# A change to a kernel

A Trainium2 kernel in Tile. Each change is traced through the code before it is run; then its result is given, and at the end why.

## The inputs

From the reference program:

~~~python
D_MODEL = 1024
BATCH = 1
SEQ = 256
DEPTH = 2
CTX_LEN = 256
GRID_W = 64
HEAD_DIM = 64
ROPE_BASE = 10000.0
EPS = 1e-6
CHUNK = 128
D_RET = D_MODEL // 2
D_MLSTM = D_MODEL // 2
H_RET = D_RET // HEAD_DIM
H_MLSTM = D_MLSTM // HEAD_DIM
CONV_W = 3
AB_IN = 4 * D_RET + 4 * D_MLSTM + 4 * H_MLSTM
AB_SPLITS = tuple(int(s) for s in np.cumsum([D_RET] * 4 + [D_MLSTM] * 4))
H_ATTN = D_MODEL // HEAD_DIM
H_KV = 4
GQA_G = H_ATTN // H_KV
WINDOW = 128
BLK = 128
ATTN_IN = D_MODEL + 2 * H_KV * HEAD_DIM
D_FF = ((8 * D_MODEL // 3 + 255) // 256) * 256
N_MIXERS = 2
N_LAYERS_A = (DEPTH + 1) // 2
N_LAYERS_B = DEPTH // 2
N_MOD = 6
MLA_HEADS = 16
Q_LORA = 512
KV_LORA = 256
QK_NOPE = 64
QK_ROPE = 32
V_HEAD = 64
ROPE_THETA = 10000.0
Q_BLOCK = 128
MASK_VALUE = -1e30
GDN_HEADS = 8
GDN_DK = 128
GDN_DV = 128
CONV_K = 4
CHUNK_2 = 64
D_FF_2 = 2816
N_EXPERTS = 8
TOP_K = 2
D_FF_EXPERT = 1408
MLA_IN = Q_LORA + KV_LORA + QK_ROPE
_drawn_inputs = setup_inputs
def setup_inputs(seed=0):
    out = dict(first_inputs(seed))
    for name, value in second_inputs(seed + 1).items():
        if name != "x":
            out[name + "_2"] = value
    return out
def setup_inputs(seed=0):
    import zlib
    import numpy as np
    out = dict(_drawn_inputs(seed))
    spreads = {}
    factors = {'norm_w': 3.653,
     'ret_norm_w': 6.27,
     'mlstm_conv_b': 8.0,
     'mlstm_norm_w': 8.0,
     'attn_q_norm_w': 8.0,
     'attn_k_norm_w': 8.0,
     'attn_sink': 8.0,
     'norm_mix_2': 2.932,
     'mla_q_norm_2': 7.936,
     'mla_kv_norm_2': 3.218,
     'gdn_out_norm_2': 10.787,
     'norm_ffn_2': 8.0}
    for name, (base, spread) in spreads.items():
        noise = np.random.default_rng([zlib.crc32(name.encode()), seed]).standard_normal(out[name].shape)
        drawn = base * np.exp(spread * noise) if base else spread * noise
        out[name] = __import__('jax').numpy.asarray(drawn.astype(out[name].dtype))
    for name, factor in factors.items():
        out[name] = (out[name] * factor).astype(out[name].dtype)
    return out
~~~

## The kernel

This version passes the check below. Parts that the changes do not touch are left out, as marked.

~~~python
import itertools
import math
from contextlib import ExitStack
import numpy as np
import concourse.bass as bass
import concourse.tile as tile
from concourse import mybir
F32 = mybir.dt.float32
FR = mybir.dt.float32r
I32 = mybir.dt.int32
U32 = mybir.dt.uint32
AF = mybir.ActivationFunctionType
# ... lines 13 to 15 left out
P = 128
D = 1024
# ... lines 18 to 138 left out
def weight_order(where, part):
    n = lambda pack: range(len(where[pack]))
    down = lambda pack: [(pack, i, where[pack][i][1] // D) for i in n(pack)]
    up = lambda pack, k=4: [(pack, i, k) for i in n(pack)]
# ... lines 143 to 164 left out
def host_consts():
# ... lines 166 to 173 left out
    inv = (f(10000.0) ** (-np.arange(16, dtype=f) / f(16))).astype(f)
# ... lines 175 to 230 left out
class Route:
# ... lines 232 to 269 left out
        vec = k.nc.vector
# ... lines 271 to 275 left out
        vec.scalar_tensor_tensor(out=lg, in0=self.logits[b], scalar=self.job.r[b], in1=self.br, op0=ALU.mult, op1=ALU.add)
# ... lines 277 to 285 left out
        vec.tensor_tensor(out=sel[:, b], in0=one1, in1=one2, op=ALU.add)
        self.two[b] = one1, one2, m1, m2
    def soften(self, b):
        k = self.k
        gp = k.nc.gpsimd
        one1, one2, m1, m2 = self.two[b]
        w1, w2 = k.tiny(1), k.tiny(1)
        gp.tensor_tensor(out=w2, in0=m2, in1=m1, op=ALU.subtract)
        gp.tensor_tensor(out=w2, in0=k.e, in1=w2, op=ALU.pow)
        gp.tensor_scalar(w1, w2, 1.0, None, ALU.add)
        gp.tensor_tensor(out=w1, in0=w1, in1=k.minus, op=ALU.pow)
        gp.tensor_tensor(out=w2, in0=w2, in1=w1, op=ALU.mult)
        gp.tensor_scalar(one1, one1, w1, None, ALU.mult)
        gp.tensor_scalar(one2, one2, w2, None, ALU.mult)
        gp.tensor_tensor(out=self.wt[:, b], in0=one1, in1=one2, op=ALU.add)
# ... lines 301 to 335 left out
        vec, pe = k.nc.vector, k.nc.tensor
# ... lines 337 to 341 left out
        vec.tensor_reduce(out=cnt, in_=pn, axis=AX.X, op=ALU.max)
# ... lines 343 to 356 left out
        self.hi, self.lo, self.f, self.room = [None] * n, [None] * n, {}, None
# ... lines 358 to 396 left out
class Kern:
# ... lines 398 to 421 left out
    def t(self, pool, shape, tag, dt=F32, bufs=1):
        return pool.tile(shape, dt, tag=tag, name=self.uid(tag), bufs=bufs)
# ... lines 424 to 437 left out
    def col(self, name, i=0, n=1):
        g, at, _ = self.where["cols"][name]
        return self.grp[g][:, at + i:at + i + n]
    def raw(self, pack, i, c0, c1):
        o, w = self.where[pack][i]
        if self.loan and self.at + len(self.ready) >= self.loan[0]:
            t = self.loan.pop()()
# ... lines 445 to 451 left out
    def split(self, src, hi, lo):
        self.first = self.nc.scalar.copy(hi, src)
        return self.nc.vector.tensor_tensor(out=lo, in0=src, in1=hi.bitcast(F32), op=ALU.subtract)
    def wk(self, pack, i, k, lo=0, hi=None):
        n = self.where[pack][i][1] // k
        step = max(1, 1024 // n)
        for k0 in range(lo, hi or k, step):
# ... lines 459 to 461 left out
            now = self.ready.pop(0)
            for c in range(now[0].shape[1] // n):
                yield [z[:, c * n:c * n + n] for z in now]
    def ahead(self, n):
        while len(self.ready) < n and self.at + len(self.ready) < len(self.order):
# ... lines 467 to 473 left out
            lo = self.t(pool, [P, 1024], "wlo", FR, bufs=bufs)[:, :w]
            self.split(r, hi, lo)
            self.ready.append((hi, lo))
    def take(self, ws):
        self.look = 0
        ws = list(ws)
# ... lines 480 to 486 left out
    def fill(self, n=1):
        for _ in range(n):
            while self.filler:
                try:
                    self.loaded = next(self.filler[0])
                    if not self.loaded:
                        break
                except StopIteration:
                    self.filler.pop(0)
    def prefill(self):
        if self.filler and self.filler[0] in self.adas and not self.loaded:
            self.loaded = next(self.filler[0], None)
    def fill_all(self):
        while self.filler:
            self.fill()
    def pipe(self, gens, lag=1, fill=0, newest=False, side=(), until=1000, last=iter(())):
        gens, live, r = list(gens), [], 0
        while gens or live:
            if gens and r % lag == 0:
                live.append(gens.pop(0))
            elif not gens:
                next(last, None)
            for g in (reversed(list(live)) if newest else list(live)):
                try:
                    next(g)
                except StopIteration:
                    live.remove(g)
            while side and next(side[0], 1):
                side.pop(0)
            if r < until or not gens:
                self.fill(fill)
# ... lines 518 to 524 left out
        vec = self.nc.gpsimd
# ... lines 526 to 548 left out
    def head_r(self, xs, H, dim, mult, eps):
        n = len(xs)
        v = self.tiny(n * H)
        for i, x in enumerate(xs):
            sq = self.w512(H * dim).rearrange("p (h e) -> p h e", h=H)
            self.nc.scalar.activation(sq, x, AF.Square)
            self.nc.vector.tensor_reduce(out=v[:, H * i:H * i + H], in_=sq, axis=AX.X, op=ALU.add)
# ... lines 556 to 559 left out
        vec = self.nc.vector
        c = _log1p_coeffs()
        vec.tensor_scalar(p, e, c[-1], c[-2], ALU.mult, ALU.add)
        vec.tensor_tensor(out=p, in0=p, in1=e, op=ALU.mult)
# ... lines 564 to 591 left out
    def mod(self, l, pieces, m, *a):
        g = (self.ada if l else self.ada0)(l, pieces, m, *a)
        self.adas.append(g)
        self.filler.append(g)
    def ada0(self, l, halves, m, eager=False):
        nc = self.nc
        late = None
        for pc, h in halves:
# ... lines 600 to 622 left out
            if gate:
                t = self.w512()
                nc.scalar.copy(t, pa)
# ... lines 626 to 628 left out
            else:
                acc = two[:, 0].bitcast(F32)
                nc.scalar.copy(acc, pa)
# ... lines 632 to 638 left out
    def ada(self, l, pieces, m):
        nc = self.nc
        cs = [self.t(self.small, [P, 2, 512], "acc").rearrange("p a n -> p (a n)")]
        if l == 1:
            cs.append(self.t(self.gate, [P, D], "g", bufs=4))
# ... lines 644 to 670 left out
    def gates(self, m):
        nc = self.nc
        for pc in (2, 5):
            hi, lo = (self.t(self.small, [P, 8], z, FR) for z in ("ghi", "glo"))
            self.split(m[pc][:, :, 0], hi, lo)
            g = m[pc, 0] = self.t(self.gate, [P, D], "g", bufs=4)
            for h in range(2):
                pg = self.ps()
                for j in range(4):
                    k = 4 * h + j
                    for z in (hi, lo):
                        nc.tensor.matmul(pg[:, P * j:P * j + P], z[:, k:k + 1].to_broadcast([P, P]), self.idr,
                                         start=j == 0 and z is hi, stop=j == 3 and z is lo)
                nc.scalar.copy(g[:, 512 * h:512 * h + 512], pg)
                yield
    def ada_out(self, pc, h, acc, m):
        nc = self.nc
        if pc in (2, 5):
            for v in range(2):
# ... lines 690 to 692 left out
                nc.scalar.copy(m[pc, v][:, 512 * h:512 * h + 512], pg)
# ... lines 694 to 706 left out
    def parts(self):
        if not self.hl:
            self.hl = [self.t(self.hp, [P, 2, 8, P], n, FR) for n in ("hi", "lo")]
        return self.hl
    def norm_h(self, job):
        job.tiles = self.parts()
        for z, t in zip((job.hi, job.lo), job.tiles):
# ... lines 714 to 717 left out
    def xT(self, s, g, A, B, v, hi=None, lo=None):
# ... lines 719 to 724 left out
        for j in range(4):
            c = 4 * g + j
            a, bb = A[:, c, v:v + 1], B[:, c, v:v + 1]
            if j % 2:
                nc.scalar.activation(f[:, j], pt[:, P * j:P * j + P], AF.Identity, bias=bb, scale=a)
                if hi is not None:
                    last = self.split(f[:, j - 1:j + 1], hi[:, c - 1:c + 1], lo[:, c - 1:c + 1])
# ... lines 732 to 743 left out
    def lead(self, a, pack, begun, pool=None):
# ... lines 745 to 747 left out
        begun += [[], ws, [[self.ps() for _ in range(2)]]]
        for k in range(8 - TAIL):
            look, self.look = self.look, LOOK if pool else 0
            begun[0].append(next(ws))
# ... lines 752 to 754 left out
    def down(self, a, KC, pack, gate, job, early, pool, first=None, begun=None):
# ... lines 756 to 758 left out
        else:
            acc = [[self.ps() for _ in range(2)]]
            kn = [w // D for _, w in self.where[pack]]
            ws = (w for i, n in enumerate(kn) for w in self.wk(pack, i, n))
        acc.append([self.ps() for _ in range(2)])
# ... lines 764 to 769 left out
        else:
            for k in range(KC - TAIL):
                w = next(ws)
# ... lines 773 to 776 left out
                if k in AF2:
                    self.fill()
            self.fill_all()
        last = list(enumerate(self.take(ws), KC - TAIL))
# ... lines 781 to 799 left out
    def ffn(self, mods, pack, job, nxt):
        nc = self.nc
        with ExitStack() as es:
            pool = self.pool(es, "ffn")
            job.pool = pool
            h = job.hi, job.lo
# ... lines 806 to 816 left out
            a = [self.w512(256) for _ in range(2)]
# ... lines 818 to 820 left out
            for j in range(2, 22):
# ... lines 822 to 832 left out
                if j % 5:
                    self.fill()
            job = self.norm(2, nxt[1], nxt[0])
            self.norm_h(job)
            self.down([[z[:, b] for b in range(2)] for z in (ahi, alo)], 22, pack + "_out", mods[5, 0], job, {(1, 21): lambda: job.run(0, job.DONE)}, pool)
            return job
    def proj(self, h, pack, i0, n, blks, job=None, fill=0):
        acc = [self.ps()[:, :n] for _ in blks]
        ws = (w for i in range(2) for w in self.wk(pack, i0 + i, 4))
        mm = lambda a, b, k, w: self.mm3(a, [z[b][:, k] for z in h], w, k == 0, k == 7)
        if job:
            ws = self.take(ws)
            if fill:
                self.prefill()
            for a, b in zip(acc, blks):
                job.run(b, job.DONE)
                if b == 1:
                    self.fill(fill)
# ... lines 851 to 857 left out
    def ffn0(self, mods, job, nxt):
# ... lines 859 to 861 left out
        with ExitStack() as es:
# ... lines 863 to 865 left out
            for fh in range(2):
                for j in range(11 * fh, 11 * fh + 11):
                    if j < len(job.begun):
                        acc = self.ffn0_feat(j, 1, job.begun[j])
                    else:
                        acc = [self.ps() for _ in range(2)]
# ... lines 872 to 879 left out
                    self.fill()
                for n in range(2):
                    acc = [self.ps() for _ in range(4)]
                    ws = (w for i, (_, kn) in enumerate(FF0_SPLITS) for w in self.wk("ffn0_out", i_out + i, kn))
# ... lines 884 to 886 left out
                    for k in range(4 if fh and n else 11):
                        w = next(ws)
                        for b in range(4):
                            mm(b, k, w)
                        if k % 3 == 2:
                            self.fill()
# ... lines 893 to 902 left out
    def ffn0_feat(self, j, half, begun=None):
        acc, ws = begun or ([self.ps() for _ in range(2)], self.take(self.wk("ffn0_in", j, 8)))
# ... lines 905 to 910 left out
    def ffn0_begin(self, job):
        job.begun = []
        for j in range(2):
            job.begun.append(self.ffn0_feat(j, 0))
            if j == 0:
                job.run(3, job.DONE)
    def mixer0(self, mods):
        nc = self.nc
        vec, act, pe = nc.vector, nc.scalar, nc.tensor
        names = (("x", 0), ("x", 1), ("ctx", 0), ("ctx", 1))
        with ExitStack() as es:
# ... lines 922 to 926 left out
            with ExitStack() as es2:
                hp = self.pool(es2, "l0h")
                hi = self.t(hp, [P, 8, 512], "h_hi", FR)
                lo = self.t(hp, [P, 8, 512], "h_lo", FR)
# ... lines 931 to 935 left out
                self.fill()
# ... lines 937 to 941 left out
                for b, x in enumerate(xn):
                    vec.tensor_scalar(x, x, self.rms(x, D, junk[:, b % 2]), None, ALU.mult)
                    for g in range(2):
# ... lines 945 to 948 left out
                        (vec.tensor_copy if g else act.copy)(xT[:, 4 * g:4 * g + 4, P * b:P * b + P], pt)
                self.fill()
                def modulate(cs):
                    A, B = mods[1], mods[0]
                    for c in cs:
# ... lines 954 to 957 left out
                        self.split(f, hi[:, c], lo[:, c])
                modulate(range(4))
                begun = []
                for i in range(FIRST):
                    self.look = int(i < FIRST - 1)
                    with self.tc.issue_after(self.moded.ins) if i else ExitStack():
                        begun.append([acc for _, acc in self.feat((hi, lo), AB_ORDER[i], None, 0, 4, {2: self.fill_all} if i == 2 else {})])
                    if i < 2:
                        self.fill()
# ... lines 967 to 970 left out
                with ExitStack() as es3:
                    gates = self.retention((hi, lo), keep, qkv, self.pool(es3, "l0r"), gt, mix[0], begun)
                with ExitStack() as es3:
                    rows = self.mlstm_rows(*gates, keep, self.pool(es3, "l0g"))
                    q, k, v = self.mlstm_in((hi, lo), qkv, rows[-1])
            with ExitStack() as es2:
# ... lines 977 to 980 left out
                part = lambda m, hg: self.mixer0_part(m, hg, mix, gt, keep, oh, ol)
                self.mod(0, both(2, 4, 3, 5), mods)
                side = [part(0, 0), part(0, 1)]
                with ExitStack() as es3:
                    self.mlstm(q, k, v, rows, mix[1], self.pool(es3, "l0m"), side, lambda: side.append(part(1, 0)))
# ... lines 986 to 994 left out
                return self.mixer0_out(mods, oh, ol, itertools.chain(*side, part(1, 1)), room)
    def norm4(self, A, B, room):
        job = self.norm(4, A, B)
        for b in range(4):
            job.hi[b], job.lo[b] = (z[:, :, P * b:P * b + P] for z in self.h4)
# ... lines 1000 to 1011 left out
    def feat(self, h, i, acc=None, lo=0, hi=8, side={}):
        acc = acc or [self.ps() for _ in range(2)]
        for k, w in enumerate(self.wk("ab_in", i, 8, lo, hi), lo):
            side.get(k, int)()
# ... lines 1016 to 1018 left out
    def tok_v(self, h, base, dst):
        h = [[z[:, :, P * b:P * b + P] for b in range(4)] for z in h]
        for b, acc in enumerate(self.proj(h, "ab_in", base, 512, range(4))):
            self.nc.scalar.copy(dst[:, b, :, 0:64], acc.rearrange("p (h e) -> p h e", h=8))
    def stack(self, qk, i, room, kl):
# ... lines 1024 to 1027 left out
        for z, src in ((q2, q), (k2, k)):
            nc.scalar.copy(z[own], src)
        nc.vector.tensor_tensor(out=q2[other], in0=q, in1=q2[own].bitcast(F32), op=ALU.subtract)
        nc.scalar.copy(k2[other], k)
# ... lines 1032 to 1037 left out
    def retention(self, h, keep, qkv, hp, gt, mix, begun):
        nc = self.nc
        vec, act, pe = nc.vector, nc.scalar, nc.tensor
# ... lines 1041 to 1049 left out
        for name, base in (("q", 0), ("k", 2)):
            dst = self.t(qkv, [P, 4, 512], name)
            qk.append(dst)
            for j in range(2):
                i = base + j
                for u, acc in self.feat(h, i, begun[i], 4) if i < FIRST else self.feat(h, i):
                    d = dst[:, 2 * j + u]
                    act.copy(d, acc)
                    turned.append(lambda d=d: turn(d))
                    if len(turned) > 2:
                        turned.pop(0)()
# ... lines 1061 to 1065 left out
        def tables(hd):
            lgf, lgb = self.col("lg", hd), self.col("lg", 8 + hd)
            T = self.t(hp, [P, 2, 384], "rT", bufs=2)
# ... lines 1069 to 1082 left out
        def pair(pr):
            kl = self.t(hp, [P, 512], "kl", FR, bufs=2)
            room = [self.t(self.gate, [P, 2, 512], "g", FR, bufs=4) for _ in range(2)]
            st = []
            for i in range(2):
# ... lines 1088 to 1091 left out
                near = self.t(hp, [P, 512], "rst", bufs=4)
                far = self.t(self.wp, [P, 1024], "raw", bufs=RAW_BUFS)
                st.append([near[:, :256], near[:, 256:], far[:, :512], far[:, 512:]])
# ... lines 1095 to 1115 left out
            act.copy(o, pO)
# ... lines 1117 to 1120 left out
            act.copy(mix[:, :, 2 * pr:2 * pr + 2].rearrange("p b h e -> p b (h e)"), pt)
# ... lines 1122 to 1133 left out
        self.filler.append(others())
        self.pipe((pair(pr) for pr in range(4)), lag=1, fill=2, newest=True)
# ... lines 1136 to 1143 left out
    def mlstm_in(self, h, qkv, turn):
        vec, act = self.nc.vector, self.nc.scalar
        qk = []
        for ci, name in enumerate(("q", "k")):
            dst = self.t(qkv, [P, 4, 512], name)
            qk.append(dst)
# ... lines 1150 to 1167 left out
    def mlstm_rows(self, gi, gf, keep, gp):
        nc = self.nc
        vec, act, pe = nc.vector, nc.scalar, nc.tensor
        row = lambda tag: self.t(gp, [64, 512], tag)
# ... lines 1172 to 1175 left out
        vec.scalar_tensor_tensor(out=gf, in0=gf, scalar=0.0, in1=l1p, op0=ALU.min, op1=ALU.subtract)
# ... lines 1177 to 1180 left out
        def scan(dst, d0, d1, op0, op1):
            f = lambda z, s: z[0:8, s]
            L, C = slice(0, 256), slice(256, 512)
            vec.tensor_tensor_scan(out=f(dst, C), data0=f(d0, C), data1=f(d1, C), initial=0.0, op0=op0, op1=op1)
            vec.tensor_tensor_scan(out=f(dst, L), data0=f(d0, L), data1=f(d1, L), initial=dst[0:8, 511:512],
# ... lines 1186 to 1190 left out
        vec.tensor_tensor(out=a_, in0=gi, in1=b_, op=ALU.subtract)
        scan(mx, a_, a_, ALU.max, ALU.max)
        m_ = row("ge")
        vec.tensor_tensor(out=m_, in0=b_, in1=mx, op=ALU.add)
# ... lines 1195 to 1198 left out
        def turn():
            for src, dst in ((a_, aT), (m_, eT)):
# ... lines 1201 to 1203 left out
                if src is a_:
                    act.copy(dst, pt)
# ... lines 1206 to 1209 left out
    def mlstm(self, q_, k_, mv, rows, mix, mp, side, half):
        nc = self.nc
        vec, act, pe, gp = nc.vector, nc.scalar, nc.tensor, nc.gpsimd
        mxh, mxl, aT, eT, nT, _ = rows
# ... lines 1214 to 1218 left out
        def weights(hd, dr):
# ... lines 1220 to 1227 left out
            for s in ORDER[dr]:
                for lo, hi in PIECES[dr][s]:
                    act.activation(W[:, at:at + hi - lo], pM[:, lo:hi], AF.Exp, bias=aT[:, s, rw:rw + 1], scale=-1.0)
                    out.append((at, s, lo, hi))
                    at += hi - lo
# ... lines 1233 to 1237 left out
            gp.affine_select(out=own, in_=own, pattern=[[0, 4], [sg, P]], compare_op=ALU.is_ge, fill=0.0,
                             base=0, channel_multiplier=-sg)
            yield W, out
        def weigh(W, pieces, p01, pS):
            blk = {(b, b): P * b for b in range(4)}
            for at, s, lo, hi in pieces:
                w = W[:, at:at + hi - lo]
                vec.scalar_tensor_tensor(out=w, in0=pS[s][:, lo:hi], scalar=0.125, in1=w, op0=ALU.mult, op1=ALU.mult)
                for b in range(lo // P, hi // P):
                    blk[s, b] = at + P * b - lo
# ... lines 1248 to 1279 left out
        for r in range(10):
# ... lines 1281 to 1283 left out
            for w in new:
                next(w)
            for dr in range(2):
                if new:
                    W.setdefault(r, []).append(next(new[dr]))
# ... lines 1289 to 1292 left out
            for _ in range(2):
                while side and next(side[0], 1):
                    side.pop(0)
            if r in MF:
                self.fill()
    def mixer0_part(self, m, hg, mix, gt, keep, oh, ol):
        nc = self.nc
        x4 = mix[m][:, :, 4 * hg:4 * hg + 4]
        v = self.tiny(16)
        v4 = v.rearrange("p (b h) -> p b h", b=4)
        for u in (slice(0, 2), slice(2, 4)):
            sq = self.w512().rearrange("p (b h e) -> p b h e", b=2, h=4)
            nc.scalar.activation(sq, x4[:, u], AF.Square)
            nc.vector.tensor_reduce(out=v4[:, u], in_=sq, axis=AX.X, op=ALU.add)
# ... lines 1307 to 1313 left out
        for cc in (2 * hg, 2 * hg + 1):
# ... lines 1315 to 1325 left out
    def mixer0_out(self, mods, oh, ol, side, room):
        next(side, None)
        xs = [self.x[:, 0], self.x[:, 1], self.cx[:, 0], self.cx[:, 1]]
        for n in range(2):
            acc = [self.ps() for _ in range(4)]
# ... lines 1331 to 1335 left out
            for k, w in enumerate(ws):
                for b in range(4):
                    mm(b, k, w)
                    next(side, None)
                if k == 4:
                    for _ in side:
                        pass
# ... lines 1343 to 1349 left out
    def attn1(self, mods, job):
        nc = self.nc
        vec, act, pe, gp = nc.vector, nc.scalar, nc.tensor, nc.gpsimd
        with ExitStack() as es:
# ... lines 1354 to 1359 left out
            def tables():
                cos, sin = (self.col(n, 0, 64).rearrange("p (b j) -> p b j", b=2) for n in ("cos_tok", "sin_tok"))
                for name, scale in (("qn", 0.125), ("kn", 1.0)):
                    C = self.t(pool, [P, 2, 2, 32], "C" + name)
# ... lines 1364 to 1370 left out
            def rope(x, out, name, b, H):
                C, S = tab[name]
# ... lines 1373 to 1378 left out
            h = job.hi, job.lo
# ... lines 1380 to 1382 left out
            hp, kp = self.pool(es2, "ath"), self.pool(es3, "atk")
            qT = self.t(pool, [P, 16, 256], "qT", FR)
            kT, kl = (self.t(pool, [P, 4, 512], n, FR) for n in ("kT", "kl"))
            def keys():
# ... lines 1387 to 1389 left out
                for b in range(4):
                    act.copy(v[:, b], accs[b][:, 256:])
                k3 = [z[:, :256].rearrange("p (h e) -> p h e", h=4) for z in accs]
                r = [z for u in range(2) for z in self.head_r(k3[2 * u:2 * u + 2], 4, 64, 1.0 / 64, EPS)]
                for b in range(4):
                    kn = self.w512(256).rearrange("p (h e) -> p h e", h=4)
                    vec.tensor_tensor(out=kn, in0=k3[b], in1=r[b].unsqueeze(2).to_broadcast([P, 4, 64]), op=ALU.mult)
                    kd.append(self.t(kp, [P, 4, 2, 64], "kd", bufs=4))
# ... lines 1398 to 1402 left out
                    act.copy(kd[b][:, :, 1], kd[b][:, :, 0])
# ... lines 1404 to 1409 left out
            def queries(n):
# ... lines 1411 to 1414 left out
                qs = [self.t(hp, [P, 8, 2, 64], "qn", FR, bufs=2) for _ in range(2)]
# ... lines 1416 to 1421 left out
                for b in range(2):
                    for g in range(2):
# ... lines 1424 to 1427 left out
                        act.copy(qT[:, 8 * n + 4 * g:8 * n + 4 * g + 4, P * b:P * b + P], pt)
            first, q0, q1 = keys(), queries(0), queries(1)
            next(first)
            self.fill()
            next(q0)
            next(first, None)
            es3.close()
            self.fill()
            next(q1)
            next(q0, None)
            self.fill()
            self.h4s.close()
            self.hp = self.pool(self.es, "hp", right=False)
# ... lines 1441 to 1443 left out
            act.copy(mask, self.col("win_mask", 0, 256))
            nsink = self.t(pool, [P, 16], "nsink")
            gp.tensor_scalar(nsink, self.col("sink", 0, 16), -1.0, None, ALU.mult)
            def unit(b, pr, e, g2, PT, po):
# ... lines 1448 to 1451 left out
                for i in range(2):
# ... lines 1453 to 1457 left out
                    vec.tensor_reduce(out=mx[:, i:i + 1], in_=z, axis=AX.X, op=ALU.max)
                    pS.append(z)
# ... lines 1460 to 1464 left out
                for i in range(2):
                    p = self.t(pool, [P, 512], "pexp", bufs=4)
                    act.activation(p, pS[i], AF.Exp, bias=mx[:, i:i + 1], scale=r[:, i:i + 1], accum_out=den[:, i:i + 1])
                    px.append(p)
# ... lines 1469 to 1475 left out
                for i in range(2):
# ... lines 1477 to 1479 left out
                    act.copy(PT[:, :, 2 * g2 + i], pt)
# ... lines 1481 to 1483 left out
                if e == 0:
                    po.append(self.ps())
# ... lines 1486 to 1501 left out
            self.pipe(units(), fill=1, newest=True, side=[q1], last=lead)
            for _ in lead:
                pass
# ... lines 1505 to 1508 left out
            self.down(a, 8, "attn_out", mods[2, 0], job, {(1, 4): lambda: job.run(0, job.DONE)}, self.pool(es, "wx"), None, begun)
            self.tmp = self.small, 4
            return job
    def mla(self, mods, job):
        nc = self.nc
        vec, act, pe, gp = nc.vector, nc.scalar, nc.tensor, nc.gpsimd
        H = 16
        scale = 96 ** -0.5
        with ExitStack() as es:
# ... lines 1518 to 1522 left out
            C = self.t(pool, [P, 2, 2, 16], "C")
# ... lines 1524 to 1556 left out
            hp = self.pool(es3, "mlah")
            job.room = lambda b: self.t(hp, [P, H, 96], "cat0").rearrange("p h e -> p (h e)")[:, :D]
            h = job.hi, job.lo
            def latent(i0, dim, n, w, out):
# ... lines 1561 to 1565 left out
                for b in range(2):
                    if n > dim:
                        act.copy(kr[:, b], acc[b][:, dim:])
# ... lines 1569 to 1571 left out
                    ss.append(s)
# ... lines 1573 to 1584 left out
            kr = self.t(hp, [P, 2, 32], "kr")
            kvl, ql = ([self.t(hp, [P, kc, 256], f"l{kc}{i}", FR) for i in range(2)] for kc in (2, 4))
            cat = [self.t(hp, [P, H, 96], f"cat{b}") for b in range(2)]
            def cat_T(b, dst):
                for g in range(4):
# ... lines 1590 to 1592 left out
                    act.copy(dst[:, 4 * g:4 * g + 4, P * b:P * b + P], pt[0:96])
                    yield
            self.pipe([latent(0, 256, 288, "mla_kvn", kvl), latent(2, 512, 512, "mla_qn", ql)], fill=1, newest=True)
            def kv_up(n):
                w = list(self.wk("mla_kvb", n, 2))
                for b in range(2):
                    for hf in range(2):
# ... lines 1600 to 1603 left out
                        if n == 0:
                            act.copy(cat[b][:, 8 * hf:8 * hf + 8, 0:64], acc.rearrange("p (h e) -> p h e", h=8))
                        else:
                            done = act.copy(v[:, b, 512 * hf:512 * hf + 512], acc)
                if n:
                    self.table(AF.Exp, done)
                if n == 0:
                    for b in range(2):
                        rk = self.t(hp, [P, 32], "rk", bufs=2)
                        rope(kr[:, b:b + 1], b, 1, rk.unsqueeze(1))
                        gp.tensor_copy(cat[b][:, :, 64:96], rk.unsqueeze(1).to_broadcast([P, H, 32]))
                yield
                if n == 0:
                    for b in range(2):
                        for _ in cat_T(b, kT):
                            pass
            self.pipe([kv_up(0), kv_up(1)], fill=1, newest=True)
            cat = [self.t(hp, [P, H, 96], f"cat{b}") for b in range(2)]
            for n in range(3):
                w = list(self.wk("mla_qb", n, 4))
                for b in range(2):
# ... lines 1625 to 1627 left out
                    act.copy(cat[b].rearrange("p h e -> p (h e)")[:, 512 * n:512 * n + 512], acc)
            for b in range(2):
                rope(cat[b][:, :, 64:96], b, H, cat[b][:, :, 64:96])
            self.fill()
            for _ in cat_T(0, qT):
                pass
            oh, ol = self.parts()
            mask = self.t(hp, [P, P], "mask", FR)
            act.copy(mask, self.col("causal", 0, P))
            room = lambda n, tag: self.t(hp, [P, n, 512], tag)
            pexp, pT = ([t[:, i] for t in z for i in range(t.shape[1])] for z in (
                [room(2, f"l4{i}") for i in range(2)], [room(3, "cat0"), room(1, "l20")]))
            def unit(b, c):
# ... lines 1641 to 1647 left out
                vec.tensor_reduce(out=mx, in_=pS, axis=AX.X, op=ALU.max)
# ... lines 1649 to 1664 left out
                act.copy(PT, pt)
# ... lines 1666 to 1675 left out
            self.pipe((unit(b, c) for b in range(2) for c in range(8)), fill=1, newest=True,
                      side=[cat_T(1, qT)], last=lead)
            for _ in lead:
                pass
# ... lines 1680 to 1683 left out
            self.down(a, 8, "mla_out", mods[2, 0], job, {(1, 4): lambda: job.run(0, job.DONE)}, self.pool(es, "wx"), None, begun)
            self.tmp = self.small, 4
            return job
    def gdn(self, mods, job):
        nc = self.nc
        vec, act, pe, gp = nc.vector, nc.scalar, nc.tensor, nc.gpsimd
        H = 8
        with ExitStack() as es:
# ... lines 1692 to 1699 left out
            kt, vb, kT = (self.t(pool, [P, 2, H, P], n) for n in ("kt", "vb", "kT"))
            kqT = self.t(pool, [P, H, 2, 2, P], "kqT")
            LS = self.t(pool, [P, 2, H, 2, P], "LS")
            groups = [(b, h0) for h0 in (0, 4) for b in range(2)]
            bc4 = lambda z: z.unsqueeze(2).to_broadcast([P, 4, P])
            bcm = lambda z: z.unsqueeze(1).to_broadcast([P, 4, P])
            h4of = lambda pt: pt.rearrange("p (h t) -> p h t", h=4)
            def four(f, h0):
                p = h4of(self.ps())
# ... lines 1709 to 1715 stand in the diff
                pg = h4of(self.ps())
                for i in range(4):
                    pe.matmul(pg[:, i], g[:, b, h0 + i:h0 + i + 1].to_broadcast([P, P]), tri, start=True, stop=True)
                for i in range(4):
                    hd = h0 + i
                    vec.tensor_scalar(LS[:, b, hd, 1], pg[:, i], gc[:, b, hd:hd + 1], 0.0, ALU.subtract, ALU.min)
            def small(b, h0):
                t = kqT[:, h0:h0 + 4, b, 0]
                return t[:, :, :64], t[:, :, 64:], wide[:, b, h0:h0 + 4]
            def within(b, h0):
                h4 = slice(h0, h0 + 4)
                L = LS[:, b, h4, 0]
                pp = four(lambda h: (kT[:, b, h], kqT[:, h, b, 0]), h0)
                vec.tensor_tensor(out=L, in0=pp, in1=LS[:, b, h4, 1], op=ALU.mult)
                bc = lambda name: self.col(name, 0, 64).unsqueeze(1).to_broadcast([P, 4, 64])
                x, z, _ = small(b, h0)
                for s in (up, down):
                    gp.tensor_tensor(out=z[s], in0=L[s, :, s], in1=bc("lvl1T")[s], op=ALU.mult)
                vec.tensor_tensor(out=z, in0=bc("ident64"), in1=z, op=ALU.subtract)
                vec.transpose(out=x, in_=z)
            def attend(b, h0):
                S = LS[:, b, h0:h0 + 4, 1]
                pp = four(lambda h: (kT[:, b, h], kqT[:, h, b, 1]), h0)
                vec.tensor_tensor(out=S, in0=pp, in1=S, op=ALU.mult)
            def blocks(f):
                p = h4of(self.ps())[:, :, :32]
                for q in (up, down):
# ... lines 1743 to 1745 left out
            def level(lv, b, h0):
                s = 2 << lv
                x, z, w = small(b, h0)
                L = LS[:, b, h0:h0 + 4, 0]
                first = lambda t: t.rearrange("p h (n u s) -> p h n u s", u=2, s=s)[:, :, :, 0]
                half = lambda t: t.rearrange("p h (n s) -> p h n s", s=s)
                if lv < 5:
                    act.activation(w, blocks(lambda i, q: (L[q, i, q], first(x)[q, i])), AF.Copy, scale=-1.0)
                    yield
                    p = blocks(lambda i, q: (z[q, i], w[q, i]))
                if lv < 4:
                    mask = self.col("lvl", 32 * lv, 32).unsqueeze(1).to_broadcast([P, 4, 32])
                    vec.copy_predicated(first(x), half(mask).bitcast(I32), half(p))
                    yield
                    vec.transpose(out=z, in_=x)
                elif lv == 4:
                    pz = h4of(self.ps())[:, :, :32]
                    for q in (0, 64):
                        for i in range(4):
                            pe.matmul(pz[q:q + 32, i], w[q:q + 64, i], z[q:q + 64, i, 32:], start=True, stop=True)
# ... lines 1766 to 1776 stand in the diff
                    act.activation(w, p[down], AF.Copy, scale=-1.0)
                    yield
# ... lines 1779 to 1792 stand in the diff
                Dt = LS[:, :, :, 1].rearrange("p b h t -> p (b h) t")
# ... lines 1794 to 1807 stand in the diff
                h = job.hi, job.lo
                h2 = job.tiles
                ab = self.t(hp, [P, 2, 2, H], "ab")
                zo = 0
                for n, z0 in enumerate((696, 0, 348)):
                    zn = (328, 348, 348)[n]
                    w = self.where["gdn_z"][2 * n][1] // 4
                    for b, acc in enumerate(self.proj(h, "gdn_z", 2 * n, w, range(2), job if n == 0 else None)):
                        act.activation(sz[:, b, z0:z0 + zn], acc[:, :zn], AF.Silu)
                        if n == 0:
                            act.copy(ab[:, b], acc[:, zn:zn + 16].rearrange("p (a h) -> p a h", a=2))
                act.activation(beta, ab[:, :, 0], AF.Sigmoid)
                a, e, l = (self.t(hp, [P, 2, H], n) for n in ("ga", "ge", "gl"))
# ... lines 1821 to 1827 left out
                act.activation(ea, self.col("a_log", 0, H), AF.Exp)
                vec.scalar_tensor_tensor(out=g, in0=a, scalar=-1.0, in1=bc(ea), op0=ALU.mult, op1=ALU.mult)
                pc = self.ps()[:, :32].rearrange("p (a b h) -> p a b h", a=2, b=2)
                for b in range(2):
                    pe.matmul(pc[:, 0, b], tri, g[:, b], start=True, stop=True)
                    pe.matmul(pc[:, 1, b], ones, g[:, b], start=True, stop=True)
                vec.tensor_copy(gc, pc[:, 0])
                vec.tensor_tensor(out=ek, in0=pc[:, 1], in1=gc, op=ALU.subtract)
                act.activation(ek, ek, AF.Exp)
# ... lines 1837 to 1842 stand in the diff
                        accs = [self.ps()[:, :256] for _ in range(2)]
                        for k, w in enumerate(self.wk("gdn_in", i, 8)):
# ... lines 1845 to 1850 stand in the diff
                            cw = lambda tap: self.col("gconv_w", 24 * tap + c)
                            y = self.t(hp, [P, 256], "cv", bufs=2)
                            act.activation(y, acc, AF.Copy, scale=cw(3))
                            for sh in (1, 2, 3):
                                vec.scalar_tensor_tensor(out=y[:, sh:], in0=acc[:, :256 - sh], scalar=cw(3 - sh),
                                                         in1=y[:, sh:], op0=ALU.mult, op1=ALU.add)
                            f = self.t(hp, [P, 256], "fT", bufs=6)
                            act.activation(f, y, AF.Silu)
                            fT.append(f)
                        yield
                    h4 = slice(4 * hg, 4 * hg + 4)
                    back, keys = [], []
                    for b in range(2):
# ... lines 1864 to 1866 left out
                        if typ == 2:
# ... lines 1868 to 1870 left out
                        if typ == 1:
                            vec.tensor_tensor(out=kt[:, b, h4], in0=pt, in1=bc4(r), op=ALU.mult)
                            kb = h4of(self.t(hp, [P, 512], "kb", bufs=2))
                            gp.tensor_tensor(out=kb, in0=kt[:, b, h4], in1=bc4(beta[:, b, h4]), op=ALU.mult)
                            back += [(kt[:, b, h4], kT[:, b, h4]), (kb, kqT[:, h4, b, 0])]
                            keys.append((b, h4))
                        else:
                            vec.tensor_scalar(r, r, P ** -0.5, None, ALU.mult)
                            q = h4of(self.t(hp, [P, 512], "kb", bufs=2))
                            vec.tensor_tensor(out=q, in0=pt, in1=bc4(r), op=ALU.mult)
                            back.append((q, kqT[:, h4, b, 1]))
                    yield
                    for src, dst in back:
                        pt = h4of(self.ps())
                        for i in range(4):
                            pe.transpose(pt[:, i], src[:, i], self.ident)
# ... lines 1887 to 1907 stand in the diff
            wT = {h0: X[1, h0] for h0 in (0, 4)}
            def solve(b, h0):
                h4 = slice(h0, h0 + 4)
                z = Z[b, h0]
                act.copy(vb[:, b, h4], four(lambda h: (z[:, h - h0], vb[:, b, h]), h0))
                if b:
                    act.copy(wT[h0], four(lambda h: (kt[:, b, h], z[:, h - h0]), h0))
            def first(h0):
                h4 = slice(h0, h0 + 4)
                act.copy(S1[:, h4], four(lambda h: (kt[:, 0, h], vb[:, 0, h]), h0))
                vec.tensor_copy(o[0, h0], four(lambda h: (LS[:, 0, h, 1], vb[:, 0, h]), h0))
            def second():
# ... lines 1920 to 1926 left out
                for h0, h4 in halves:
                    po = four(lambda h: (LS[:, 1, h, 1], vb[:, 1, h]), h0)
                    vec.tensor_tensor(out=o[1, h0], in0=o[1, h0], in1=po, op=ALU.add)
            def scaled(b):
                rs = self.head_r([o[b, 0], o[b, 4]], 4, P, 1.0 / P, EPS)
                for h0, r in zip((0, 4), rs):
                    z = h4of(sz[:, b, P * h0:P * h0 + 512])
                    gp.tensor_tensor(out=z, in0=z, in1=bc4(r), op=ALU.mult)
# ... lines 1935 to 1943 left out
            for b, h0 in sorted(groups):
# ... lines 1945 to 1958 left out
            for _ in self.lead(a, "gdn_out", begun, wx):
                pass
            self.down(a, 8, "gdn_out", mods[2, 0], job,
# ... lines 1962 to 1977 left out
    def experts(self, rnd, mods, route, pool):
        nc = self.nc
        vec, act, pe, gp = nc.vector, nc.scalar, nc.tensor, nc.gpsimd
# ... lines 1981 to 1987 left out
        def flush():
            while late:
                late.pop(0)()
        def gather(pr, steps=None):
# ... lines 1992 to 2016 left out
            if steps:
                px = [bank() for _ in range(4)]
# ... lines 2019 to 2037 left out
            for i in range(2):
# ... lines 2039 to 2043 left out
                act.copy(GT, pt[:, :256])
# ... lines 2045 to 2048 left out
                act.copy(ws, pw)
                back.append((GT, ws))
        def expert(e):
# ... lines 2052 to 2060 left out
            for j in range(6):
# ... lines 2062 to 2071 left out
                late.append(lambda j=j, a=a, cn=n // 256: turn(j, a, cn))
                self.fill()
            acc = [self.ps() for _ in range(2)]
            kn = [w // D for _, w in self.where[f"moe_out{e}"]]
# ... lines 2076 to 2088 left out
            def scatter():
# ... lines 2090 to 2095 left out
                for b in range(2):
                    for hf in range(2):
# ... lines 2098 to 2101 left out
                        self.resid(self.x[:, b], gate, hf, po, None if e == 7 else gp)
# ... lines 2103 to 2107 left out
            if e % 2:
                late.append(scatter)
        got, ys = {}, {}
        self.filler.append(gather(0, steps))
        while 0 not in got:
            self.fill()
        for e in range(8):
            if e % 2 == 0 and e < 6:
                self.filler.append(gather(e // 2 + 1))
# ... lines 2117 to 2122 left out
    def final(self, y, fn):
        job = self.norm(2, None, None)
        def half(b, h):
# ... lines 2126 to 2128 left out
            last = eng.tensor_tensor(out=y[:, b, s], in0=self.x[:, b, s], in1=fn[:, s], op=ALU.mult)
# ... lines 2130 to 2142 left out
    def main(self, out):
# ... lines 2144 to 2148 left out
        for l, mixer in enumerate((self.mixer0, self.attn1, self.mla, self.gdn)):
            job = mixer(m, job) if l else mixer(m)
            self.fill_all()
            if l < 3:
# ... lines 2153 to 2156 left out
                self.filler.append(self.gates(m))
# ... lines 2158 to 2172 left out
~~~

## The check

Each version is built for the chip and then run in the instruction-level simulator with its race detector on. The run must end, and the outputs must be finite and agree with the reference within bounds. A version can fail by a data race, a semaphore race, a deadlock, NaN or inf, wrong values, a read of memory that it has not written, or a refusal by the build. The simulator fills memory that was never written with NaN and refuses most reads of bytes that still belong to an earlier tile. Tile gives a tile its slot at its first write; tiles of one tag take their slots in the order in which the code first writes them, while other ready work may be reordered; a deadlock over slots is found when the kernel is built.

## Change 1, to the kernel above

~~~diff
--- before.py
+++ after.py
@@ -1709,7 +1709,6 @@
                 for i in range(4):
                     pe.matmul(p[:, i], *f(h0 + i), start=True, stop=True)
                 return p
-            Z, X = {}, {}
             up, down = slice(0, 64), slice(64, P)
             wide = self.t(pool, [P, 2, H, 32], "wide")
             def decay(b, h0):
@@ -1766,11 +1765,8 @@
                     vec.tensor_copy(x[32:64, :, :32], p[32:64])
                     for q in (0, 64):
                         vec.tensor_copy(z[q:q + 32, :, 32:], pz[q:q + 32])
-                    yield
-                    act.copy(Z[b, h0][up, :, up], z[up])
-                    vec.tensor_copy(Z[b, h0][down, :, down], z[down])
                 else:
-                    w = X[b, h0][down, :, :64]
+                    w = L[down, :, up]
                     p = h4of(self.ps())[:, :, :64]
                     for i in range(4):
                         pe.matmul(p[down, i], L[up, i, down], x[up, i], start=True, stop=True)
@@ -1779,14 +1775,11 @@
                     p = h4of(self.ps())[:, :, :64]
                     for i in range(4):
                         pe.matmul(p[up, i], w[:, i], z[down, i], start=True, stop=True)
-                    vec.tensor_copy(Z[b, h0][up, :, down], p[up])
-            def levels(lv):
-                live = [level(lv, b, h0) for b, h0 in groups]
-                while live:
-                    for g_ in list(live):
-                        if next(g_, 1):
-                            live.remove(g_)
-            def inverse():
+                    vec.tensor_copy(L[up, :, down], p[up])
+                    gp.memset(w, 0.0)
+                    act.copy(L[up, :, up], z[up])
+                    vec.tensor_copy(L[down, :, down], z[down])
+            def decays():
                 for b, h0 in groups:
                     decay(b, h0)
                     yield
@@ -1794,14 +1787,23 @@
                 act.activation(Dt, Dt, AF.Exp)
                 gp.affine_select(out=Dt, in_=Dt, pattern=[[0, 16], [1, P]], compare_op=ALU.is_ge, fill=0.0, base=0,
                                  channel_multiplier=-1)
-                for b, h0 in groups:
+            def inverse(h0):
+                for b in range(2):
                     within(b, h0)
-                    if b:
-                        yield
-                        yield
-                for lv in range(4):
-                    levels(lv)
                     yield
+                for lv in range(6):
+                    live = [level(lv, b, h0) for b in range(2)]
+                    while live:
+                        for g_ in list(live):
+                            if next(g_, 1):
+                                live.remove(g_)
+                            yield
+            running = []
+            def drip():
+                if running:
+                    r_ = running.pop(0)
+                    if not next(r_, 1):
+                        running.append(r_)
             with ExitStack() as es2:
                 hp = self.pool(es2, "gdh")
                 job.room = lambda b: kt[:, 0].rearrange("p h t -> p (h t)")
@@ -1837,6 +1839,8 @@
                 act.activation(egc, gc, AF.Exp)
                 vec.tensor_tensor(out=be, in0=beta, in1=egc, op=ALU.mult)
                 def feats(typ, hg):
+                    if typ == 2:
+                        running.append(inverse(4 * hg))
                     fT = []
                     for j in range(2):
                         i = 4 * typ + 2 * hg + j
@@ -1845,6 +1849,7 @@
                             for u in range(2):
                                 self.mm3(accs[u], [z[:, P * u:P * u + P] for z in w], [z[:, :, k] for z in h2],
                                          k == 0, k == 7)
+                            drip()
                         for u in range(2):
                             acc = accs[u]
                             c = 2 * i + u
@@ -1887,21 +1892,17 @@
                         act.copy(dst, pt)
                     for b, h4 in keys:
                         gp.tensor_tensor(out=kt[:, b, h4], in0=kt[:, b, h4], in1=bc4((ek, be)[b][:, b, h4]), op=ALU.mult)
-                inv = inverse()
                 self.pipe((feats(typ, hg) for typ in (1, 2, 0) for hg in range(2)), lag=2, fill=1, until=8, newest=True,
-                          side=[inv])
-                for _ in inv:
-                    pass
+                          side=[decays()])
+            while running:
+                drip()
+            for b, h0 in groups:
+                attend(b, h0)
+            self.fill()
             self.hl = None
-            Zt, Xt = (self.t(self.hp, [P, 2, 8, P], n) for n in ("lo", "hi"))
-            gp.memset(Zt[down, :, :, up], 0.0)
-            for b, h0 in groups:
-                Z[b, h0], X[b, h0] = Zt[:, b, h0:h0 + 4], Xt[:, b, h0:h0 + 4]
-            for lv in (4, 5):
-                levels(lv)
-                for b in range(2):
-                    attend(b, 4 * (lv - 4))
-                self.fill()
+            Xt = self.t(self.hp, [P, 2, 8, P], "hi")
+            X = {(b, h0): Xt[:, b, h0:h0 + 4] for b, h0 in groups}
+            Z = {(b, h0): LS[:, b, h0:h0 + 4, 0] for b, h0 in groups}
             pool = self.pool(gd2, "gd3")
             S1 = self.t(pool, [P, H, P], "S1")
             o = {(b, h0): self.t(pool, [P, 4, P], "o", bufs=2) if b else X[b, h0] for b, h0 in groups}
~~~

### Trace

1. The diff, in order.
 - The empty `Z, X = {}, {}` goes; both names are bound later.
 - `level`, lv 4: loses a `yield` and the copies of `z` into Z.
 - `level`, lv 5: `w` moves from the "hi" tile to `L[down, :, up]`. The result goes to `L[up, :, down]`, `w` is zeroed by `gp.memset`, and `z` is copied into the diagonal blocks of `L`.
 - `levels` goes. `inverse` splits into `decays()` (decay, Exp and `affine_select` on `LS[..., 1]`) and `inverse(h0)` (`within`, then six levels for b = 0, 1). `running` and `drip` are new.
 - `feats`: typ 2 appends `inverse(4 * hg)` to `running`, and every k of the weight loop calls `drip()`.
 - `pipe` gets `side=[decays()]`. After it come a drain of `running`, four `attend`s and one `fill`.
 - The "lo" tile is no longer taken here; Z becomes a view of LS plane 0.

2. Lv 5, in-place use of `L`. Does anything overwrite bytes still wanted? The first matmul reads `L[up, i, down]` and `x[up, i]`, and its result goes to `w` on partitions 64-127, columns 0-63. The second reads `w` and `z[down, i]`, then `L[up, :, down]` is written from `p[up]`, then `w` is zeroed. Each reader is traced before its overwriter, and Tile derives the semaphores for WAR and RAW from the access patterns. The diagonal blocks are overwritten last, after the earlier levels have read them. All four blocks of `L` are thereby defined: inverse, inverse, product and zero. This closes.

3. Operand legality. `gp.memset(w, 0.0)` targets SBUF; the Trainium skill only forbids GpSimd on PSUM. The scalar and vector copies at partition starts 0 and 64 go from SBUF or PSUM to SBUF. Matmul operands keep both sides on the same 64 partitions. This closes.

4. Lv 4 without the `yield`. The writes to `z[q:q + 32, :, 32:]` are followed by the end of the generator, and `next(g_, 1)` returns 1, so it is removed from `live`. Lv 5 then reads `z` as a later instruction. This closes.

5. PSUM slots. `accs` holds two tiles across the eight k trips, and both are first written at k = 0, before the first `drip()`. A drip takes at most two more tiles (`p`, and `pz` at lv 4), each read out by an instruction traced in the same step. The allocation lines are left out, but no printed line makes an evacuation depend on a later tile of the tag. No cycle is found.

6. Order of `running` against the keys. The generators are (1,0), (1,1), (2,0), (2,1), (0,0), (0,1), called A to F. With `lag=2` they start at r = 0, 2, 4, 6, 8, 10. Each has one `yield` per j (two) and one before the `back` loop, so it runs for four rounds. A: r0 j=0, r1 j=1, r2 forms `back`, r3 writes `kT` and `kqT` for heads 0-3. C starts at r4, after that. B finishes at r5 and D starts at r6. So `kT` and `kqT[..., 0]` are traced before `inverse(0)` and `inverse(4)` read them. This closes.

7. Order of `running` against the decay plane. `within` runs `vec.tensor_tensor(out=L, in0=pp, in1=LS[:, b, h4, 1], op=ALU.mult)`, which needs plane 1 after Exp and the causal select. Is that traced before the first `within`?
 - In `pipe` the loop `for g in ...: next(g)` comes first in a round, and `while side and next(side[0], 1): side.pop(0)` comes after it.
 - A `yield` makes `next` return None, which stops the while, so `decays` gets one step per round.
 - r0: `decay(0,0)`. r1: `decay(1,0)`. r2: `decay(0,4)`. r3: `decay(1,4)`, suspended at the fourth `yield`.
 - r4: C is appended, and with `newest=True` it advances first. It runs `running.append(inverse(0))`, then the k loop with eight drips before its first `yield`.
 - First drip: `within(0, 0)`. Second drip: `within(1, 0)`. Only after C and then B have advanced does the fifth step of `decays` trace `act.activation(Dt, Dt, AF.Exp)` and `gp.affine_select`.

8. Could the scheduler put the Exp in front? The Exp writes bytes that `within` reads and is traced after it, so Tile records a WAR dependency and keeps the read first. The bytes come from `vec.tensor_scalar(LS[:, b, hd, 1], ..., ALU.subtract, ALU.min)`: written, finite and ordered. No race and no unwritten read results; the operand is simply the earlier value.

9. Did the old form have this order? In the old `inverse`, Exp, `affine_select` and `within(0,0)` stood in one generator, in that sequence, in its fifth step at the end of r4. The split removed the program order, and no printed line replaces it.

10. Size of the effect. For groups (0,0) and (1,0), `L` becomes the key product times min(difference, 0) instead of its exponential. A near pair in time should have a factor near 1 and gets one near 0; distant pairs get large negative factors. `L` is written nowhere else before the levels consume it, so the inverse for heads 0-3 in both blocks is wrong. `solve` and the state for those heads follow. Heads 4-7 are correct: D starts at r6, after Exp.
 Could the wrong triangular system overflow? Negative factors that grow with distance make the inverse grow along 64 or 128 rows, and `head_r` squares the outputs, so inf is possible if the gates are strong. The input spreads for the gates are not printed; moderate decay keeps values finite, and the norm then rescales them.

11. Remaining places. `attend` is after the pipe and sees plane 1 after Exp. `Z` reads LS plane 0 after lv 5. `X` comes from a fresh "hi" tile, whose parts are written as `wT`, and as `o[0, h0]` in `first`, before they are read. One `fill` fewer loses no work; `fill_all` follows the mixer.

12. Forecast. The fault of step 7 follows from trace order alone, on every schedule: heads 0-3 use the log decay without mask or exponential. The build, slots and semaphores show no fault in the printed lines. Finite but wrong outputs are expected, with overflow a lesser possibility.

Verdict before the run: it gives wrong values (chance of passing: 4 in 100).

### Result

The version produced NaN or inf.

~~~text
NonfiniteError: dt.float32@hi_2733_15179_set:[[2048, 128], [1, 512]]_acted has 1796 nonfinite elements, 2.740478515625%
~~~

## Trying a fix

Steps 7 and 10 found this fault. The 1796 nonfinite elements stand in 512 columns of a 2048-wide "hi" tile, the width of one `X[b, h0]`, likely `o[0, 0]`. `decays` must trace its Exp and `affine_select` by r3, before C's first drip at r4.

~~~diff
--- before.py
+++ after.py
@@ -1783,5 +1783,6 @@
                 for b, h0 in groups:
                     decay(b, h0)
-                    yield
+                    if (b, h0) != groups[-1]:
+                        yield
                 Dt = LS[:, :, :, 1].rearrange("p b h t -> p (b h) t")
                 act.activation(Dt, Dt, AF.Exp)
~~~

With three yields, the fourth step of `decays`, at the end of r3, traces the last decay, the Exp and the causal select. C appends `inverse(0)` only at r4, so every `within` reads the finished plane and heads 0-3 get bounded factors. No tile is added. The remaining risk is a second fault behind the overflow, such as a left-out use of LS plane 0; the printed order of lv 5 and of Z shows none. Chance of passing: 88 in 100.

The patched version passed the check.

The pass confirms that the trace order of the Exp, the select and `within` was the fault; it was not run on a chip. The patch cures it. It gives up one `yield`: the last `decay` now shares a step with the Exp and select. The try's "likely `o[0, 0]`" is a guess that fits "acted": `scaled` hands that view to `head_r`, which reads it in `nc.scalar.activation(sq, x, AF.Square)`.

## Why change 1 failed

The rule comes from the code: `within` reads plane 1 of LS as a decay factor, so `act.activation(Dt, Dt, AF.Exp)` and `affine_select` must be traced before it. Tile orders accesses by their place in the program and cannot know which value a reader wants. Before the change one generator, `inverse`, held all of them in sequence, and that alone protected these lines. A chip would be harmed too: the wrong order is in the program itself, whatever overflows.

The trace in hindsight. Steps 6 to 9 reached the cause, and the passing run of the patched version bears out their round count. The wrong step is 10, with the ranking in 12: "moderate decay keeps values finite, and the norm then rescales them". Moderate decay was assumed, though step 10 itself says that the input spreads for the gates are not printed. The printed code leaned the other way: `ALU.min` with 0.0 bounds the factor only from above, so distant pairs can get magnitudes far over 1, and six levels multiply blocks of them together before `four(lambda h: (kt[:, b, h], z[:, h - h0]), h0)` uses the inverse. The norm cannot help a value whose square in `head_r` overflows. The size itself was not computable from what is printed.

Of the two operations that `within` missed, the Exp is the one that does the damage: the same min with 0 already sets pairs of positive difference to zero.

To carry over. When one generator is split into two that are advanced separately, here one as `side` of `pipe` and one by `drip`, count the rounds in which a producer's last step and a consumer's first step are traced. If both fall in one round, as both did here in r4, the order inside the round decides. If an Exp is skipped ahead of a triangular inverse, weigh overflow above finite wrong values.
